# A change to a kernel

A Trainium2 kernel in Tile for eight cores. Each change is traced through the code before it is run; then its result is given, and at the end why.

## The inputs

From the reference program:

~~~python
D_MODEL = 2048
BATCH = 1
SEQ = 256
DEPTH = 2
HEAD_DIM = 128
BRANCH_HEADS = 4
BRANCH_WIDTH = BRANCH_HEADS * HEAD_DIM
N_BRANCH = 4
A_KV_HEADS = 2
A_HALF_WINDOW = 128
B_WIN_ROWS = 8
B_WIN_COLS = 16
C_PATTERNS = ((128, 1), (512, 4), (2048, 16))
C_GROUPS = len(C_PATTERNS)
C_KV_HEADS = BRANCH_HEADS
D_KV_HEADS = 2
GRID_W = 64
ROPE_THETA = 10000.0
Q_BLOCK = 128
NORM_EPS = 1e-6
F32 = jnp.float32
IN_SPLITS = (
    BRANCH_WIDTH, A_KV_HEADS * HEAD_DIM, A_KV_HEADS * HEAD_DIM, BRANCH_WIDTH,
    BRANCH_WIDTH, BRANCH_WIDTH, BRANCH_WIDTH, BRANCH_WIDTH,
    C_GROUPS * BRANCH_WIDTH, C_KV_HEADS * HEAD_DIM, C_KV_HEADS * HEAD_DIM, BRANCH_WIDTH,
    BRANCH_WIDTH, D_KV_HEADS * HEAD_DIM, D_KV_HEADS * HEAD_DIM, BRANCH_WIDTH,
    N_BRANCH * D_MODEL,
)
IN_WIDTH = sum(IN_SPLITS)
IN_OFFSETS = tuple(int(o) for o in np.cumsum(IN_SPLITS)[:-1])
kernel_name = 'hybrid_gated_four_mixer_encoder'
_drawn_inputs = setup_float32
def setup_float32(seed: int = 0) -> dict:
    key = jax.random.key(0)
    ks = jax.random.split(key, 11)
    nrm = jax.random.normal
    return {
        'x': nrm(ks[0], (BATCH, SEQ, D_MODEL), F32),
        'norm_g': 1.0 + 0.02 * nrm(ks[1], (DEPTH, D_MODEL), F32),
        'w_in': nrm(ks[2], (DEPTH, D_MODEL, IN_WIDTH), F32) * D_MODEL ** -0.5,
        'gate_b': 0.1 * nrm(ks[3], (DEPTH, N_BRANCH, D_MODEL), F32),
        'a_sink': 0.5 * nrm(ks[4], (DEPTH, BRANCH_HEADS), F32),
        'b_rpb': 0.1 * nrm(ks[5], (DEPTH, BRANCH_HEADS, 2 * B_WIN_ROWS - 1, 2 * B_WIN_COLS - 1), F32),
        'd_q_norm': 1.0 + 0.02 * nrm(ks[6], (DEPTH, HEAD_DIM), F32),
        'd_k_norm': 1.0 + 0.02 * nrm(ks[7], (DEPTH, HEAD_DIM), F32),
        'w_branch': nrm(ks[8], (DEPTH, N_BRANCH, BRANCH_WIDTH, D_MODEL), F32) * BRANCH_WIDTH ** -0.5,
        'w_out': nrm(ks[9], (DEPTH, D_MODEL, D_MODEL), F32) * D_MODEL ** -0.5,
        'final_norm_g': 1.0 + 0.02 * nrm(ks[10], (D_MODEL,), F32),
    }
def setup_float32(seed=0):
    import zlib
    import numpy as np
    out = dict(_drawn_inputs(seed))
    spreads = {}
    factors = {'norm_g': 8.0,
     'gate_b': 8.0,
     'a_sink': 8.0,
     'b_rpb': 6.749,
     'd_q_norm': 8.0,
     'd_k_norm': 8.0,
     'final_norm_g': 2.865}
    for name, (base, spread) in spreads.items():
        noise = np.random.default_rng([zlib.crc32(name.encode()), seed]).standard_normal(out[name].shape)
        drawn = base * np.exp(spread * noise) if base else spread * noise
        out[name] = __import__('jax').numpy.asarray(drawn.astype(out[name].dtype))
    for name, factor in factors.items():
        out[name] = (out[name] * factor).astype(out[name].dtype)
    return out
def setup_inputs():
    return {k: jnp.asarray(v).astype(jnp.bfloat16) for k, v in setup_float32(0).items()}
~~~

## The kernel

This version passes the check below. Parts that the changes do not touch are left out, as marked.

~~~python
import ml_dtypes
import numpy as np
import concourse.bass as bass
import concourse.tile as tile
from concourse import mybir
BF = mybir.dt.bfloat16
F16 = mybir.dt.float16
F32 = mybir.dt.float32
AF = mybir.ActivationFunctionType
ALU = mybir.AluOpType
AX = mybir.AxisListType
GROUP = [list(range(8))]
# ... lines 13 to 23 left out
def _tables():
# ... lines 25 to 50 left out
    cs = np.clip(t % 64 - 8, 0, 64 - 16)
    col = t % 64
# ... lines 53 to 79 left out
def kernel(tc, ins, outs):
    nc = tc.nc
    x, w_in = ins["x"], ins["w_in"]
    V, S, P, T, Q = nc.vector, nc.scalar, nc.gpsimd, nc.tensor, nc.sync
# ... lines 84 to 93 left out
    dd = Q.snap((pid // 6) * 6656)
    own = Q.snap(pid * 256)
    ctb = Q.snap(t128 + 3584)
    def pick(c_off, t2_off):
        return Q.snap(c_off * not2 + t2_off * is2)
    import contextlib
    with contextlib.ExitStack() as st:
        cst = st.enter_context(tc.sbuf_pool(name="cst", bufs=1))
        wpl = st.enter_context(tc.sbuf_pool(name="wpl", bufs=1))
        wk = st.enter_context(tc.sbuf_pool(name="wk", bufs=2))
        psp = st.enter_context(tc.psum_pool(name="psp", bufs=4))
        psa = st.enter_context(tc.psum_pool(name="psa", bufs=4))
        def pj(shape=(128, 256), dt=F32, name="pj"):
            t = psp.tile([128, 512], dt, name=name, tag="pj")
            return t[:, 0:256] if len(shape) == 2 else t[:].rearrange("p (a f) -> p a f", a=2)
        def pa(shape=(128, 512), dt=F32, name="pa"):
            return psa.tile(list(shape), dt, name=name, tag="pa")
        idb = cst.tile([128, 128], BF, name="idb")
        S.dma_start(out=idb[:], in_=eye_d[:, :])
        vg = cst.tile([16, 128], BF, name="vg")
        Q.dma_start(out=vg[:], in_=ins["norm_g"][0].rearrange("(k p) -> k p", p=128))
        ones = cst.tile([128, 128], F32, name="ones")
# ... lines 116 to 129 stand in the diff
        def pace(d):
            for other in ([loads[-2]] if len(loads) >= 2 else []) + ([gate_on[0]] if gate_on[0] is not None else []):
                tc.add_manual_dep(d.ins, other.ins.name,
                                  mybir.DependencyInfo(mybir.DependencyClass.Sync, mybir.DependencyReason.DATA),
                                  reason="pace")
            loads.append(d)
        def fetch(w, c, src, h, paced):
            d = Q.dma_start(out=w[:, h, :, c], in_=src.rearrange("(r e p) c -> e p r c", e=2, p=128)[h])
            if paced:
                pace(d)
        def load_unit(l, key, off, paced=True):
            w = wpl.tile([128, 2, 8, 128], BF, name=f"w{key}{l}", tag="wu", bufs=6)
            for e in range(2):
                fetch(w, slice(0, 128), w_in[l, :, bass.ds(off, 128)], e, paced)
            W[l, key] = w
        def load_pair(l, key, off, paced=True):
            w = wpl.tile([128, 2, 8, 256], BF, name=f"w{key}{l}", tag="wp", bufs=6)
            for e in range(2):
                fetch(w, slice(0, 256), w_in[l, :, bass.ds(off, 256)], e, paced)
            W[l, key] = w
        def load_two(l, key, off0, off1, paced=True):
            w = wpl.tile([128, 2, 8, 256], BF, name=f"w{key}{l}", tag="wp", bufs=6)
            for i, o in enumerate((off0, off1)):
                for e in range(2):
                    fetch(w, slice(i * 128, (i + 1) * 128), w_in[l, :, bass.ds(o, 128)], e, paced)
            W[l, key] = w
        offs = {}
        offs["q0"] = pick(ctb, dd + p128 * 2)
        offs["k0"] = pick(ctb + 1536, dd + p128 + 512)
        offs["q1"] = pick(ctb + 512, dd + p128 * 2 + 128)
        offs["q2"] = pick(ctb + 1024, t128 + 1536)
        offs["k1"] = pick(t128 + 3072, t128 + 2048)
        offs["v0"] = pick(ctb + 2048, dd + p128 + 768)
        offs["v1"] = pick(Q.snap(((pid % 4) // 2) * 6656) + p128 * 2 + 1152, t128 + 2560)
        offs["z"] = pick(ctb + 2560, dd + p128 * 2 + 1024)
        for n in range(4):
            offs["g", n] = Q.snap(own + (8192 + n * 2048))
        def load_w_rest(l):
            wb = wpl.tile([128, 16, 256], BF, name=f"wb{l}", tag="wp", bufs=6)
            wbv = ins["w_branch"][l].rearrange("n (m p) d -> p (n m) d", p=128)
            for e in range(2):
                pace(Q.dma_start(out=wb[:, e * 8:e * 8 + 8], in_=wbv[:, e * 8:e * 8 + 8]))
            W[l, "wb"] = wb
            wo = wpl.tile([128, 2, 8, 256], BF, name=f"wo{l}", tag="wp", bufs=6)
# ... lines 174 to 180 stand in the diff
        S.dma_start(out=vr[20:22, :], in_=ins["d_k_norm"][:, :])
        Q.dma_start(out=vr[16:18, :], in_=ins["norm_g"][1, bass.ds(own, 256)].rearrange("(k p) -> k p", p=128))
        load_unit(0, "k1", offs["k1"], False)
# ... lines 184 to 213 stand in the diff
        ones16 = cst.tile([128, 128], F16, name="ones16")
        V.memset(ones16[:], 256.0)
        idf = tab[:, 1280:1408]
        perm = [tab[:, 0:128], tab[:, 128:256]]
        idh = cst.tile([128, 128], F16, name="idh")
        V.tensor_copy(out=idh[:], in_=idf)
        idr = cst.tile([128, 128], BF, name="idr")
        V.tensor_copy(out=idr[:], in_=tab[:, 1416:1544])
        perm16 = cst.tile([128, 2, 128], F16, name="perm16")
        V.tensor_copy(out=perm16[:], in_=tab[:, 0:256].rearrange("p (a q) -> p a q", a=2))
        id5 = cst.tile([128, 128], F32, name="id5")
        P.tensor_scalar(id5[:], idf, 1.0 / 32, None, ALU.mult)
        col = lambda c: tab[:, 1408 + c:1409 + c]
        gbh = cst.tile([128, 16], F32, name="gbh")
        P.tensor_scalar(gbh[:], vc[:, 16:32], -1.0, None, ALU.mult)
        g1s = cst.tile([128, 2], F32, name="g1s")
        P.tensor_scalar(g1s[:], vc[:, 32:34], 1.0 / 16, None, ALU.mult)
        for key in ("q2",):
            load_unit(0, key, offs[key], False)
        load_two(0, "v", offs["v0"], offs["v1"], False)
        msk = cst.tile([128, 3, 2, 256], BF, name="msk")
        Q.dma_start(out=msk[:], in_=mask_d[bass.ds(pid, 1)].rearrange("o p s b k -> (o p) s b k"))
        rpb = ins["b_rpb"]
        bias = []
        for l in range(2):
            br = cst.tile([128, 2, 4, 64], BF, name=f"br{l}")
            for r in range(4):
                src = bass.AP(rpb.tensor if hasattr(rpb, "tensor") else rpb,
                              Q.snap((pid % 4) * 465 + (l * 1860 + (7 - r) * 31 + 15 - 63)),
                              [[1, 64], [31, 4], [1, 64]])
                Q.dma_start(out=br[(r % 2) * 64:(r % 2) * 64 + 64, r // 2], in_=src)
            bias.append(br)
        skr = cst.tile([128, 2, 2], BF, name="skr")
        Q.dma_start(out=skr[:], in_=bass.AP(ins["a_sink"].tensor if hasattr(ins["a_sink"], "tensor") else ins["a_sink"],
                                            Q.snap((pid % 2) * 2), [[0, 128], [4, 2], [1, 2]]))
        xo = cst.tile([128, 2, 256], BF, name="xo")
        Q.dma_start(out=xo[:], in_=xv[:, :, bass.ds(own, 256)])
        gfb = cst.tile([128, 256], BF, name="gfb")
        Q.dma_start(out=gfb[:], in_=ins["final_norm_g"][:].rearrange("(o d) -> o d", o=1).broadcast_to([128, 256]))
        load_unit(0, "z", offs["z"])
# ... lines 254 to 261 stand in the diff
        for l in range(2):
            sk = cst.tile([128, 3, 2], F32, name=f"sk{l}")
            V.memset(sk[:], NEG)
            for s in range(2):
                for b in range(2):
                    V.tensor_scalar(sk[:, s, b:b + 1], skr[:, l, s:s + 1], col(5), col(6), ALU.mult, ALU.add)
            nsk = cst.tile([128, 3, 2], F32, name=f"nsk{l}")
            V.tensor_scalar(nsk[:], sk[:], -1.0, None, ALU.mult)
            sink.append((sk, nsk))
            mb = cst.tile([128, 2, 256], BF, name=f"mb{l}")
            P.tensor_scalar(mb[:], bias[l][:].rearrange("p b j k -> p b (j k)"), col(7), None, ALU.mult)
            P.tensor_tensor(out=mb[:], in0=mb[:], in1=msk[:, 2], op=ALU.add)
            m2.append(mb)
            gq = cst.tile([128, 2], F32, name=f"gq{l}")
            for a, r in enumerate((34 + l, 36 + l)):
                V.tensor_scalar(gq[:, a:a + 1], vc[:, r:r + 1], col(3), col(4), ALU.mult, ALU.add)
            gp_ps = pa([128, 2], name="gp")
            T.matmul(gp_ps[:], lhsT=perm[0], rhs=gq[:], start=True, stop=True)
            gp = cst.tile([128, 2], F32, name=f"gpp{l}")
            V.tensor_copy(out=gp[:], in_=gp_ps[:])
            gqs.append((gq, gp))
# ... lines 283 to 289 left out
            tabs = cst.tile([128, 4, 256], F32, name=f"rt{l}", tag="rt")
# ... lines 291 to 295 left out
        xoT = cst.tile([128, 2, 256], BF, name="xoT")
        xog = cst.tile([128, 2, 256], F32, name="xog", tag="jx")
        def residual():
            xo_ps = pa([128, 2, 256], BF, name="xops")
            for eb in range(2):
                for b in range(2):
                    T.transpose(xo_ps[:, eb, b * 128:(b + 1) * 128], xo[:, b, eb * 128:(eb + 1) * 128], idb[:])
            V.tensor_copy(out=xoT[:], in_=xo_ps[:])
            for eb in range(2):
                P.tensor_scalar(xog[:, eb], xoT[:, eb], g1s[:, eb:eb + 1], None, ALU.mult)
        def make_rstd(ss, scale, l):
            ms = wk.tile([128, 2], F32, name=f"ms{l}", tag="ms_", bufs=1)
            V.tensor_scalar(ms[:], ss, 1.0 / (2048 * scale), EPS / scale, ALU.mult, ALU.add)
            dg = wk.tile([128, 2, 128], F32, name=f"dg{l}", tag="dg_", bufs=1)
            for b in range(2):
                V.tensor_scalar(dg[:, b], idf, ms[:, b:b + 1], None, ALU.mult)
            rp = pa([128, 256], name="rp")
            T.matmul(rp[:], lhsT=ones[:], rhs=dg[:].rearrange("p b q -> p (b q)"), start=True, stop=True)
            R = wk.tile([128, 256], F32, name=f"R{l}", tag="R_", bufs=1)
            S.activation(R[:], rp[:], AF.Ln)
            S.activation(R[:], R[:], AF.Exp, scale=-0.5)
            Ri = wk.tile([128, 256], F32, name=f"Ri{l}", tag="R2_", bufs=1)
            V.tensor_scalar(Ri[:], rp[:], col(1), None, ALU.mult)
            rc = wk.tile([128, 2], F32, name=f"rc{l}", tag="rc_", bufs=1)
            S.activation(rc[:], ms[:], AF.Ln)
            S.activation(rc[:], rc[:], AF.Exp, scale=-0.5)
            return rc, R, Ri
# ... lines 323 to 329 stand in the diff
            SD = F16 if l == 0 else BF
            one_ = ones16 if l == 0 else onesb
            order = [*range(0, 16, 2), *range(1, 16, 2)] if l == 0 else list(range(16))
            sk, nsk = sink[l]
            def part(ps, w, h, src, c0=0, lo=False):
                for k in order[8 * h:8 * h + 8]:
                    T.matmul(ps, lhsT=w[:, k % 2, k // 2, c0:c0 + 128], rhs=src(k), start=(k == order[0] and src is hT),
                             stop=(k == order[-1] and (src is hL or not lo)))
            def unit(ps, w, c0, lo=False):
                for h in range(2):
                    for src in ((hT, hL) if lo else (hT,)):
                        part(ps, w, h, src, c0, lo)
            def new():
                return pj([128, 256], name="u")
            def rope_a(ps, key, kind):
                U = wk.tile([128, 256], UD, name=f"U{key}", tag="U", bufs=3)
# ... lines 346 to 352 stand in the diff
                U, sq = us
                _, R, Ri = rstd()
                pp = pa([128, 512], name="pp")
                sel = 0 if kind < 2 else 1
                if kind < 2:
                    T.matmul(pp[:, 256:512], lhsT=one_[:], rhs=sq[:], start=True, stop=True)
                T.matmul(pp[:, 0:256], lhsT=perm[sel] if l == 0 else perm16[:, sel], rhs=U[:], start=True, stop=True)
                if kind < 2:
                    ct, sn = tq[l][:, 2 * kind], tq[l][:, 2 * kind + 1]
                    rf = wk.tile([128, 256], F32, name=f"rf{key}", tag="rf", bufs=2)
                    V.scalar_tensor_tensor(rf[:], pp[:, 256:512], col(0), Ri[:], ALU.mult, ALU.add)
                    S.activation(rf[:], rf[:], AF.Ln)
                    S.activation(rf[:], rf[:], AF.Exp, scale=-0.5)
# ... lines 366 to 368 left out
                t1 = wk.tile([128, 256], F32, name=f"t1{key}", tag="t1", bufs=2)
                t2 = wk.tile([128, 256], F32, name=f"t2{key}", tag="t2", bufs=2)
                P.tensor_tensor(out=t1[:], in0=U[:], in1=ct, op=ALU.mult)
                V.tensor_tensor(out=t2[:], in0=pp[:, 0:256], in1=sn, op=ALU.mult)
                V.tensor_tensor(out=t1[:], in0=t1[:], in1=t2[:], op=ALU.add)
                o = wk.tile([128, 256], QD, name=f"r{key}{l}", tag=f"r{key}", bufs=1)
                if other is None:
                    V.scalar_tensor_tensor(o[:], t1[:], scale, rf[:], ALU.mult, ALU.mult)
                else:
                    V.tensor_tensor(out=t1[:], in0=t1[:], in1=rf[:], op=ALU.mult)
                    V.scalar_tensor_tensor(o[:], t1[:], col(7), other[:], ALU.mult, ALU.add)
# ... lines 380 to 382 left out
            Pm = wk.tile([128, 3, 2, 256], F16, name=f"P{l}", tag="P", bufs=1)
            def scores(j, q, k):
                sp = pa([128, 2, 256], name="sp")
                mk = msk[:, j] if j < 2 else m2[l][:]
                for b in range(2):
                    T.matmul(sp[:, b], lhsT=(idb if j < 2 else idr)[:], rhs=mk[:, b], start=True, stop=False)
                    T.matmul(sp[:, b], lhsT=q[:, b * 128:(b + 1) * 128], rhs=k[:], start=False, stop=True)
                V.tensor_reduce(nm[:, j], sp[:], AX.X, ALU.max, negate=True)
                V.tensor_tensor(out=nm[:, j], in0=nm[:, j], in1=nsk[:, j], op=ALU.min)
                for b in range(2):
                    S.activation(Pm[:, j, b], sp[:, b], AF.Exp, bias=nm[:, j, b:b + 1], accum_out=ls[:, j, b:b + 1])
            zr = wk.tile([128, 3, 256], F32, name=f"zr{l}", tag="zr", bufs=1)
# ... lines 395 to 401 stand in the diff
            fv = wk.tile([128, 2, 128], F16, name=f"fv{l}", tag="fv", bufs=1)
            def vproj(b):
                rc = rstd()[0]
                ps = new()
                for k in order:
                    T.matmul(ps[:], lhsT=hB(k, b), rhs=W[l, "v"][:, k % 2, k // 2], start=(k == order[0]), stop=(k == order[-1]))
                S.activation(vv[:, b], ps[:].rearrange("p (s d) -> p s d", s=2), AF.Copy, scale=rc[:, b:b + 1])
# ... lines 409 to 421 stand in the diff
                gr = wk.tile([128, 2, 256], F32, name="gr", tag="gr", bufs=2)[:, :, 0:w_]
                V.tensor_tensor(out=gr, in0=ps[:, :, 0:w_], in1=rstd()[1][:, o_:o_ + w_].rearrange("p (o f) -> p o f", o=1).broadcast_to([128, 2, w_]), op=ALU.mult)
                for db in range(2):
                    c = l * 8 + n * 2 + db
                    S.activation(gr[:, db], gr[:, db], AF.Exp, scale=-1.0, bias=gbh[:, c:c + 1])
                return gr
            def gate_2(n, gr, b=None):
                V.tensor_scalar(gr, gr, 2.0 ** 60, None, ALU.min)
                S.activation(gr, gr, AF.Ln, bias=1.0)
                w_ = 256 if b is None else 128
# ... lines 432 to 449 stand in the diff
                            for k in order:
# ... lines 451 to 459 stand in the diff
                V.tensor_tensor(out=zr[:, 2], in0=pk1[:], in1=R[:], op=ALU.mult)
                ck = wk.tile([128, 256], F32, name="ck", tag="ck", bufs=1)
                S.activation(ck[:], rk0[:], AF.Copy, scale=col(2))
                pq2 = new()
                unit(pq2[:], W[l, "q2"], 0, lo)
                uq2 = rope_a(pq2, "q2", 2)
# ... lines 466 to 482 stand in the diff
                V.tensor_tensor(out=c1[:], in0=nm[:, 0], in1=nm[:, 1], op=ALU.min)
                V.tensor_tensor(out=c1[:], in0=c1[:], in1=nm[:, 2], op=ALU.min)
                e1 = wk.tile([128, 3, 2], F32, name=f"e1{l}", bufs=1)
                es = wk.tile([128, 3, 2], F32, name=f"es{l}", bufs=1)
                V.tensor_tensor(out=nM[:], in0=c1[:].rearrange("p (o b) -> p o b", o=1).broadcast_to([128, 3, 2]), in1=nm[:], op=ALU.subtract)
                S.activation(e1[:], nM[:], AF.Exp, scale=col(2))
# ... lines 489 to 496 left out
                V.tensor_tensor(out=LL[:], in0=ts[:].rearrange("p (o b) -> p o b", o=1).broadcast_to([128, 3, 2]), in1=tt[:], op=ALU.subtract)
                V.scalar_tensor_tensor(LL[:], LL[:], col(2), tt[:], ALU.mult, ALU.add)
                V.tensor_tensor(out=LL[:], in0=LL[:], in1=es[:], op=ALU.add)
                V.reciprocal(out=LL[:], in_=LL[:])
# ... lines 501 to 507 stand in the diff
                g1 = gate_mm(1, dbs=(0,))
                szT = pa([128, 256], name="szT")
                for b in range(2):
                    T.matmul(szT[:, b * 128:(b + 1) * 128], lhsT=szt[:, b], rhs=idh[:], start=True, stop=True)
                szc = wk.tile([128, 256], F32, name=f"szc{l}", tag="szc", bufs=1)
                S.activation(szc[:], szT[:], AF.Copy, scale=col(2))
                pts = []
                for j in range(3):
# ... lines 516 to 518 left out
                    pt = pa([128, 2, 256], name="pt")
                    for kb in range(2):
                        for b in range(2):
                            T.matmul(pt[:, kb, b * 128:(b + 1) * 128], lhsT=Pm[:, j, b, kb * 128:(kb + 1) * 128], rhs=D[:, b], start=True, stop=True)
# ... lines 523 to 525 left out
                    else:
                        S.activation(s_[:], pt[:], AF.Copy)
                    pts.append(s_)
                gate_mm(1, ps=g1, dbs=(1,))
                send1 = wk.tile([128, 3, 256], F16, name=f"send1{l}", tag="send1", bufs=1)
                for j in range(3):
                    yp = pa([128, 256], name="yp")
                    terms = [(vv[:, :, 0], 0), (fv, 1), (fv, 2)] if j == 0 else [(vv[:, :, j - 1], j)]
                    mms = [(t_, pi, kb) for (t_, pi) in terms for kb in range(2)]
                    for i_, (t_, pi, kb) in enumerate(mms):
                        T.matmul(yp[:], lhsT=t_[:, kb], rhs=pts[pi][:, kb], start=(i_ == 0), stop=(i_ == len(mms) - 1))
                    if j == 0:
                        V.scalar_tensor_tensor(send1[:, 0], yp[:], 1.0 / 32, sz0[:], ALU.mult, ALU.mult)
# ... lines 539 to 544 stand in the diff
            send2 = [wk.tile([128, 2, 128], F16, name=f"send2{b}{l}", tag=f"send2{b}", bufs=1) for b in range(2)]
            def yz(n, m, b):
                bs = slice(b * 128, (b + 1) * 128)
                if n == 2:
                    return ev1[:, m, 0, bs]
                if n == 1:
                    return yzb[:, m, 1, bs]
                r_ = (0 if n == 0 else 2) + m // 2
                return yzb[:, r_, 0, bs] if m % 2 else ev1[:, 4 + r_, 0, bs]
# ... lines 554 to 560 stand in the diff
                    out[n] = ps
                return out
            def branch_mul(b, n, ps):
                gate = tg[3, b][:] if n == 3 else tg[n, None][:, :, b * 128:(b + 1) * 128]
# ... lines 565 to 571 left out
            def branch(b, g3):
                gr3 = gate_1(3, g3, b)
                ps = branch_mm(b)
                a = branch_mul(b, 2, ps[2])
                c = branch_mul(b, 0, ps[0])
                gate_2(3, gr3, b)
                a = add(a, c)
                a = add(a, branch_mul(b, 1, ps[1]))
                add(a, branch_mul(b, 3, ps[3]), send2[b])
            with tc.manual_schedule(engines={mybir.EngineType.PE, mybir.EngineType.DVE}):
                gr1 = gate_1(1, g1)
                gate_2(1, gr1)
# ... lines 584 to 594 stand in the diff
            wo = W[l, "wo"]
            if l == 0:
                x1 = cst.tile([128, 2, 256], F32, name="x1")
                s3 = cst.tile([128, 2, 130], F32, name="s3")
                sp = pa([128, 2], name="ssp")
                for b in range(2):
                    bs = slice(b * 128, (b + 1) * 128)
                    ps = new()
                    for eb in range(2):
# ... lines 604 to 610 stand in the diff
                            d_ = V.scalar_tensor_tensor(s3[:, b, eb * 64:(eb + 1) * 64].bitcast(F16), ps[:, es_], g2s[:, eb:eb + 1], xog[:, eb, bs], ALU.mult, ALU.add)
                        return d_
# ... lines 613 to 619 stand in the diff
                        s3_end = message()
                    for eb in range(2):
                        T.matmul(sp[:, b:b + 1], lhsT=sqx[:, eb], rhs=ones[:, 0:1], start=(eb == 0), stop=(eb == 1))
                V.tensor_copy(out=s3[:, 1, 128:130], in_=sp[:])
                gate_on[0] = s3_end
                load_unit(1, "q2", offs["q2"])
                load_two(1, "v", offs["v0"], offs["v1"])
# ... lines 627 to 633 stand in the diff
                ps = new()
                for k in range(16):
                    T.matmul(ps[:], lhsT=ev2[b][:, k // 2, k % 2], rhs=wo[:, k % 2, k // 2], start=(k == 0), stop=(k == 15), skip_group_check=True)
                    if k == 0:
# ... lines 638 to 657 stand in the diff
            load_pair(1, f"g{n}", offs["g", n])
        load_w_rest(1)
        ev3h = ev3[:].bitcast(F16)
        r1 = []
        def rstd1():
            if not r1:
                ss1 = cst.tile([128, 2], F32, name="ss1")
# ... lines 665 to 675 stand in the diff
        ov = outs[0][0].rearrange("(b p) d -> p b d", p=128)
        for b in range(2):
            ev4h = ev4[b][:].bitcast(F16)
            ss2 = wk.tile([128, 1], F32, name="ss2", tag="ss2", bufs=2)
            rcf = wk.tile([128, 1], F32, name="rcf", tag="rcf", bufs=2)
            V.tensor_reduce(ss2[:], ev4[b][:, :, 128:129].rearrange("p r o -> p o r"), AX.X, ALU.add)
            S.activation(rcf[:], ss2[:], AF.Ln, scale=1.0 / (2048 * 256), bias=epsf[:])
# ... lines 683 to 690 stand in the diff
~~~

## The check

Each version is built for the chip and then run in the instruction-level simulator with its race detector on. The run must end, and the outputs must be finite and agree with the reference within bounds. A version can fail by a data race, a semaphore race, a deadlock, NaN or inf, wrong values, a read of memory that it has not written, or a refusal by the build. The simulator fills memory that was never written with NaN and refuses most reads of bytes that still belong to an earlier tile. Tile gives a tile its slot at its first write; tiles of one tag take their slots in the order in which the code first writes them, while other ready work may be reordered; a deadlock over slots is found when the kernel is built. The race detector takes semaphore waits and drains, with what follows from them, as order. Queue order serves between TensorE's matmuls and transposes, except in the row-tile case below; on another engine it does not order a compute instruction's write after an earlier compute instruction's read, whatever the distance. It also counts as data races, when nothing orders them, two engines on one PSUM bank and 32-partition quadrant, reads included; two matmuls from different row tiles of one tiling mode into one bank and quadrant; and two Pool instructions in which different Q7 cores both read or both write the same 16 partitions, the cores being counted from each operand's start partition. A wait on an engine's compute instruction covers its earlier compute instructions. Most reads of SBUF or PSUM bytes last written under another tensor's name are refused, padding included.

## Change 1, to the kernel above

~~~diff
--- before.py
+++ after.py
@@ -116,14 +116,9 @@
         onesb = cst.tile([128, 128], BF, name="onesb")
         V.memset(onesb[:], 1.0)
         V.memset(ones[:], 1.0)
-        warm = pj(name="warm")
-        for i in range(40):
-            T.matmul(warm[:, 0:128], lhsT=onesb[:], rhs=onesb[:], start=True, stop=True)
         vr = cst.tile([40, 128], BF, name="vr")
         xs = cst.tile([128, 2, 2048], BF, name="xs", tag="big8")
         xv = x[0].rearrange("(b p) d -> p b d", p=128)
-        for c in range(4):
-            Q.dma_start(out=xs[:, :, c * 512:(c + 1) * 512], in_=xv[:, :, c * 512:(c + 1) * 512])
         W = {}
         loads = []
         gate_on = [None]
@@ -174,7 +169,14 @@
             for e in range(2):
                 fetch(wo, slice(0, 256), ins["w_out"][l], e, True)
             W[l, "wo"] = wo
-        for key in ("q0", "k0", "q1"):
+        def load_x(c):
+            Q.dma_start(out=xs[:, :, c * 512:(c + 1) * 512], in_=xv[:, :, c * 512:(c + 1) * 512])
+        W[0, "q0"] = wpl.tile([128, 2, 8, 128], BF, name="wq00", tag="wu", bufs=6)
+        for h in range(2):
+            load_x(2 * h)
+            load_x(2 * h + 1)
+            fetch(W[0, "q0"], slice(0, 128), w_in[0, :, bass.ds(offs["q0"], 128)], h, False)
+        for key in ("k0", "q1"):
             load_unit(0, key, offs[key], False)
         S.dma_start(out=vr[0:16, :], in_=ins["gate_b"][:, :, :].rearrange("l n (b p) -> (l n b) p", p=128))
         S.dma_start(out=vr[18:20, :], in_=ins["d_q_norm"][:, :])
@@ -184,30 +186,35 @@
         tab = cst.tile([128, 1544], F32, name="tab")
         Q.dma_start(out=tab[:], in_=tab_d[bass.ds(pid, 1)].rearrange("o p w -> (o p) w"))
         vc = cst.tile([128, 40], F32, name="vc")
-        gT = pj(dt=BF, name="gT")[:, 0:16]
-        T.transpose(gT, vg[:], idb[0:16, 0:16])
-        g0c = cst.tile([128, 16], F32, name="g0c")
-        V.tensor_copy(out=g0c[:], in_=gT)
         hh = [cst.tile([128, 8, 256], F16, name=f"hh{i}", tag=f"hh{i}") for i in range(2)]
         hl = [cst.tile([128, 8, 256], F16, name=f"hl{i}", tag=f"hl{i}") for i in range(2)]
         ssq = cst.tile([128, 2], F32, name="ssq")
-        xts = []
-        for c in range(4):
-            xt = pa([128, 4, 256], BF, name="xt")
-            for kk in (0, 2, 1, 3):
-                for b in range(2):
-                    T.transpose(xt[:, kk, b * 128:(b + 1) * 128], xs[:, b, (c * 4 + kk) * 128:(c * 4 + kk + 1) * 128], idb[:])
-            xts.append(xt)
-        for k in (*range(0, 16, 2), *range(1, 16, 2)):
-            src = xts[k // 4][:, k % 4]
-            last = S.activation(hh[k // 8][:, k % 8], src, AF.Copy, scale=g0c[:, k:k + 1])
-            V.scalar_tensor_tensor(hl[k // 8][:, k % 8], src, g0c[:, k:k + 1], hh[k // 8][:, k % 8], ALU.mult, ALU.subtract)
-        for b in range(2):
-            jk = wk.tile([128, 2048], BF, name="jk", tag="ev20", bufs=1)
-            sq_ = S.activation(jk[:], xs[:, b], AF.Square, accum_out=ssq[:, b:b + 1])
-            tc.add_manual_dep(sq_.ins, last.ins.name,
-                              mybir.DependencyInfo(mybir.DependencyClass.Sync, mybir.DependencyReason.DATA),
-                              reason="after x^T")
+        XO = [0, 2, 4, 6, 1, 3, 5, 7]
+        def x_transpose(h):
+            out = []
+            for c in (2 * h, 2 * h + 1):
+                xt = pa([128, 4, 256], BF, name="xt")
+                for kk in (0, 2, 1, 3):
+                    for b in range(2):
+                        T.transpose(xt[:, kk, b * 128:(b + 1) * 128], xs[:, b, (c * 4 + kk) * 128:(c * 4 + kk + 1) * 128], idb[:])
+                if h == 0:
+                    warm(6)
+                out.append(xt)
+            return out
+        def x_split(h, xts):
+            for k in XO:
+                src, g = xts[k // 4][:, k % 4], g0c[:, 8 * h + k:8 * h + k + 1]
+                S.activation(hh[h][:, k], src, AF.Copy, scale=g)
+                V.scalar_tensor_tensor(hl[h][:, k], src, g, hh[h][:, k], ALU.mult, ALU.subtract)
+        g0c = cst.tile([128, 16], F32, name="g0c")
+        warm_ps = pj(name="warm")
+        def warm(n):
+            for i in range(n):
+                T.matmul(warm_ps[:, 0:128], lhsT=onesb[:], rhs=onesb[:], start=True, stop=True)
+        jk = wk.tile([128, 2048], BF, name="jk", tag="ev20", bufs=1)
+        def x_squares():
+            for b in range(2):
+                S.activation(jk[:], xs[:, b], AF.Square, accum_out=ssq[:, b:b + 1])
         vT = pa([128, 40], BF, name="vT")
         T.transpose(vT[:, 16:38], vr[0:22, :], idb[0:22, 0:22])
         V.tensor_copy(out=vc[:, 16:38], in_=vT[:, 16:38])
@@ -254,8 +261,6 @@
         for n in range(4):
             load_pair(0, f"g{n}", offs["g", n])
         load_w_rest(0)
-        for key in ("q0", "k0", "q1", "k1"):
-            load_unit(1, key, offs[key])
         sink = []
         m2 = []
         gqs = []
@@ -323,7 +328,7 @@
         def gather(cc, i, ev, send, pat):
             inc = cc.remote_dma_broadcast_einops(ev, send, remote_sem=cc.sems[i], repeat=pat)
             return lambda: cc.wait_inc(cc.sems[i], inc, acquire=[ev])
-        def layer(l, hT, hL, hB, rstd, xres, cc, ev1, ev2, evx):
+        def layer(l, hT, hL, hB, rstd, xres, exchange):
             lo = hL is not None
             QD = F32 if l == 0 else F16
             UD = F32 if l == 0 else F16
@@ -346,7 +351,7 @@
                 S.activation(U[:], ps[:], AF.Copy)
                 sq = None
                 if kind < 2:
-                    sq = wk.tile([128, 256], SD, name=f"sq{key}", tag="sq", bufs=2)
+                    sq = wk.tile([128, 256], SD, name=f"sq{key}", tag="sq", bufs=3)
                     S.activation(sq[:], ps[:], AF.Square, scale=1.0 / 16 if l == 0 else 1.0)
                 return U, sq
             def rope_b(us, key, kind, scale, other=None):
@@ -395,7 +400,7 @@
             tz = wk.tile([128, 3, 256], F32, name=f"tz{l}", tag="tz", bufs=1)
             def sigm(sl):
                 S.activation(tz[:, sl], zr[:, sl], AF.Exp, scale=-1.0)
-                P.tensor_scalar(tz[:, sl], tz[:, sl], 2.0 ** 60, None, ALU.min)
+                V.tensor_scalar(tz[:, sl], tz[:, sl], 2.0 ** 60, None, ALU.min)
                 S.activation(tz[:, sl], tz[:, sl], AF.Ln, bias=1.0)
                 S.activation(tz[:, sl], tz[:, sl], AF.Exp, scale=-1.0)
             vv = wk.tile([128, 2, 2, 128], F16, name=f"vv{l}", tag="vv", bufs=1)
@@ -409,13 +414,15 @@
                 V.tensor_scalar(zr[:, 1, b * 128:(b + 1) * 128], ps[:, 128:256], rc[:, b:b + 1], None, ALU.mult)
                 P.tensor_scalar(fv[:, b], vv[:, b, 0], col(2), None, ALU.mult)
             tg = {}
+            marks = {}
             def gate_mm(n, b=None, ps=None, dbs=(0, 1)):
                 ps = pj([128, 2, 256], name="g") if ps is None else ps
                 for db in dbs:
                     for k in order:
                         lw = W[l, f"g{n}"][:, k % 2, k // 2, db * 128:(db + 1) * 128]
                         out = ps[:, db] if b is None else ps[:, db, 0:128]
-                        T.matmul(out, lhsT=lw, rhs=hT(k) if b is None else hB(k, b), start=(k == order[0]), stop=(k == order[-1]))
+                        d_ = T.matmul(out, lhsT=lw, rhs=hT(k) if b is None else hB(k, b), start=(k == order[0]), stop=(k == order[-1]))
+                        marks.setdefault((n, b, db), d_)
                 return ps
             def gate_1(n, ps, b=None):
                 w_, o_ = (256, 0) if b is None else (128, b * 128)
@@ -432,18 +439,35 @@
                 t_ = wk.tile([128, 2, w_], F32, name=f"tg{n}{b}", tag=f"tg{n}{b or 0}", bufs=1)
                 S.activation(t_[:], gr, AF.Exp, scale=-1.0)
                 tg[n, b] = t_
-            PE_ = {mybir.EngineType.PE}
-            with tc.manual_schedule(engines=PE_):
-                pq0, pk0, pq1, pk1 = new(), new(), new(), new()
+            ENG = {mybir.EngineType.PE, mybir.EngineType.DVE, mybir.EngineType.Activation}
+            with tc.manual_schedule(engines=ENG):
+                pq0, pk0, pq1 = new(), new(), new()
                 if l == 0:
-                    for ps, key, h, src in ((pq0, "q0", 0, hT), (pq0, "q0", 0, hL), (pq0, "q0", 1, hT), (pk0, "k0", 0, hT), (pk0, "k0", 0, hL),
-                                            (pq0, "q0", 1, hL), (pk0, "k0", 1, hT), (pk0, "k0", 1, hL)):
-                        part(ps[:], W[l, key], h, src, 0, True)
+                    warm(24)
+                    gT = warm_ps[:, 128:136].bitcast(BF)
+                    T.transpose(gT, vg[:], idb[0:16, 0:16])
+                    V.tensor_copy(out=g0c[:], in_=gT)
+                    x_split(0, x_transpose(0))
+                    def group(ps, key, g):
+                        for src in (hT, hL):
+                            for k in GR[g]:
+                                T.matmul(ps[:], lhsT=W[l, key][:, k % 2, k // 2], rhs=src(k), start=(k == 0 and src is hT), stop=(k == 15 and src is hL))
+                    GR = [[0, 2, 4, 6], [8, 10, 12, 14], [1, 3, 5, 7], [9, 11, 13, 15]]
+                    group(pq0, "q0", 0)
+                    x_split(1, x_transpose(1))
+                    for g in range(1, 4):
+                        group(pq0, "q0", g)
+                    x_squares()
                     uq0 = rope_a(pq0, "q0", 0)
+                    for g in range(4):
+                        group(pk0, "k0", g)
                     uk0 = rope_a(pk0, "k0", 1)
                     unit(pq1[:], W[l, "q1"], 0, lo)
+                    uq1 = rope_a(pq1, "q1", 0)
+                    pk1 = new()
                     unit(pk1[:], W[l, "k1"], 0, lo)
                 else:
+                    pk1 = new()
                     four = [(pq0, "q0"), (pk0, "k0"), (pq1, "q1"), (pk1, "k1")]
                     for b in range(2):
                         for ps, key in four:
@@ -451,9 +475,9 @@
                                 T.matmul(ps[:, b * 128:(b + 1) * 128], lhsT=W[l, key][:, k % 2, k // 2], rhs=hB(k, b), start=(k == 0), stop=(k == 15))
                     uq0 = rope_a(pq0, "q0", 0)
                     uk0 = rope_a(pk0, "k0", 1)
+                    uq1 = rope_a(pq1, "q1", 0)
                 rq0 = rope_b(uq0, "q0", 0, SCALE)
                 rk0 = rope_b(uk0, "k0", 1, 1.0)
-                uq1 = rope_a(pq1, "q1", 0)
                 rq1 = rope_b(uq1, "q1", 0, SCALE)
                 uk1 = rope_a(pk1, "k1", 2)
                 R = rstd()[1]
@@ -466,17 +490,18 @@
                 vproj(0)
                 scores(0, rq0, rk0)
                 rk1 = rope_b(uk1, "k1", 2, 1.0, ck)
+                vproj(1)
                 scores(1, rq1, rk0)
+                sigm(slice(1, 3))
                 rq2 = rope_b(uq2, "q2", 2, SCALE)
-                vproj(1)
                 pz = new()
                 unit(pz[:], W[l, "z"], 0)
-                scores(2, rq2, rk1)
-                sigm(slice(1, 3))
                 szt = wk.tile([128, 2, 128], F16, name=f"szt{l}", tag="szt", bufs=1)
                 P.tensor_tensor(out=szt[:].rearrange("p b d -> p (b d)"), in0=zr[:, 1], in1=tz[:, 1], op=ALU.mult)
                 szx = wk.tile([128, 256], F32, name=f"szx{l}", tag="szx", bufs=1)
-                V.scalar_tensor_tensor(szx[:], zr[:, 2], col(2), tz[:, 2], ALU.mult, ALU.mult)
+                P.tensor_tensor(out=szx[:], in0=zr[:, 2], in1=tz[:, 2], op=ALU.mult)
+                P.tensor_scalar(szx[:], szx[:], col(2), None, ALU.mult)
+                scores(2, rq2, rk1)
                 g0 = gate_mm(0)
                 nM = wk.tile([128, 3, 2], F32, name=f"nM{l}", bufs=1)
                 c1 = wk.tile([128, 2], F32, name=f"c1{l}", bufs=1)
@@ -501,7 +526,7 @@
                 V.tensor_tensor(out=LL[:], in0=LL[:], in1=e1[:], op=ALU.mult)
                 V.tensor_tensor(out=zr[:, 0], in0=pz[:], in1=R[:], op=ALU.mult)
                 sigm(slice(0, 1))
-                sz0 = wk.tile([128, 256], F32, name=f"sz0{l}", tag="sq", bufs=2)
+                sz0 = wk.tile([128, 256], F32, name=f"sz0{l}", tag="ck", bufs=1)
                 P.tensor_tensor(out=sz0[:], in0=zr[:, 0], in1=tz[:, 0], op=ALU.mult)
                 if l == 0:
                     residual()
@@ -539,6 +564,7 @@
                     else:
                         V.scalar_tensor_tensor(send1[:, j], yp[:], nc32[:], (szc if j == 1 else szx)[:], ALU.mult, ALU.add)
                 gate_2(0, gate_1(0, g0))
+                cc, ev1, ev2, evx = exchange()
                 gather(cc, 0, ev1[:], send1[:], "R p a f -> S p R a f")()
             yzb = wk.tile([128, 4, 2, 256], F16, name=f"yzb{l}", tag="yzb", bufs=1)
             wb = W[l, "wb"]
@@ -554,7 +580,7 @@
             def branch_mm(b):
                 out = {}
                 for n in (2, 0, 1, 3):
-                    ps = pj([128, 2, 256], name="br")[:, :, 0:128]
+                    ps = (pa([128, 2, 256], name="br") if n in (2, 0) else pj([128, 2, 256], name="br"))[:, :, 0:128]
                     for db in range(2):
                         for m in range(4):
                             T.matmul(ps[:, db], lhsT=wb[:, n * 4 + m, db * 128:(db + 1) * 128], rhs=yz(n, m, b), start=(m == 0), stop=(m == 3))
@@ -584,11 +610,21 @@
                 g2 = gate_mm(2)
                 g3 = gate_mm(3, 0)
                 gr2 = gate_1(2, g2)
-                V.tensor_tensor(out=yzb[:], in0=ev1[:, 4:8, 1:3], in1=ev1[:, 0:4, 1:3], op=ALU.mult)
                 gate_2(2, gr2)
+                if l == 0:
+                    gate_on[0] = marks[2, None, 1]
+                    for key in ("q0", "k0"):
+                        load_unit(1, key, offs[key])
+                for b, e in ((0, V), (1, P)):
+                    bs = slice(b * 128, (b + 1) * 128)
+                    e.tensor_tensor(out=yzb[:, :, :, bs], in0=ev1[:, 4:8, 1:3, bs], in1=ev1[:, 0:4, 1:3, bs], op=ALU.mult)
                 branch(0, g3)
                 wait_a = gather(cc, 1, ev2[0][:], send2[0][:], "R p a f -> S p R a f")
-                branch(1, gate_mm(3, 1))
+                g3 = gate_mm(3, 1)
+                if l == 0:
+                    gate_on[0] = marks[3, 1, 1]
+                    load_unit(1, "q1", offs["q1"])
+                branch(1, g3)
                 wait_b = gather(cc, 2, ev2[1][:], send2[1][:], "R p a f -> S p R a f")
                 wait_a()
                 wait_b()
@@ -604,7 +640,10 @@
                         es_ = slice(eb * 128, (eb + 1) * 128)
                         for r in range(8):
                             for db in range(2):
-                                T.matmul(ps[:, es_], lhsT=wo[:, db, r, es_], rhs=ev2[b][:, r, db], start=(r == 0 and db == 0), stop=(r == 7 and db == 1))
+                                d_ = T.matmul(ps[:, es_], lhsT=wo[:, db, r, es_], rhs=ev2[b][:, r, db], start=(r == 0 and db == 0), stop=(r == 7 and db == 1))
+                    if b == 1:
+                        gate_on[0] = d_
+                        load_unit(1, "k1", offs["k1"])
                     def message():
                         for eb in range(2):
                             es_ = slice(eb * 128, (eb + 1) * 128)
@@ -613,7 +652,7 @@
                     if b == 0:
                         message()
                         wait_a = gather(cc, 3, evx[:, 0, :, 0:128], s3[:, 0, 0:128], "R p f -> S p R f")
-                    sqx = wk.tile([128, 2, 128], F32, name=f"sqx{b}", tag="sq", bufs=2)
+                    sqx = wk.tile([128, 2, 128], F32, name=f"sqx{b}", tag="t1", bufs=2)
                     V.scalar_tensor_tensor(x1[:, :, bs], ps[:].rearrange("p (a q) -> p a q", a=2), 32.0, xres[:, :, bs], ALU.mult, ALU.add)
                     S.activation(sqx[:], x1[:, :, bs], AF.Square)
                     if b == 1:
@@ -627,7 +666,7 @@
                 wait_b = gather(cc, 4, evx[:, 1], s3[:, 1], "R p f -> S p R f")
                 wait_a()
                 wait_b()
-                return x1
+                return x1, evx
             s4 = [cst.tile([128, 129], F32, name=f"s4{b}") for b in range(2)]
             waits = []
             for b in range(2):
@@ -638,20 +677,35 @@
                         for eb in range(2):
                             T.matmul(ps[:, eb * 128:(eb + 1) * 128], lhsT=xres[:, eb, b * 128:(b + 1) * 128], rhs=id5[:], start=False, stop=False, skip_group_check=True)
                 jq = wk.tile([128, 256], F32, name="jq", tag="gm", bufs=3)
-                S.activation(jq[:], ps[:], AF.Square, scale=32.0, accum_out=s4[b][:, 128:129])
+                s4s = wk.tile([128, 1], F32, name="s4s", tag="s4s", bufs=2)
+                S.activation(jq[:], ps[:], AF.Square, scale=32.0, accum_out=s4s[:])
                 V.scalar_tensor_tensor(s4[b][:].bitcast(F16)[:, 0:256], ps[:], 2.0, gfb[:], ALU.mult, ALU.mult)
+                V.tensor_copy(out=s4[b][:, 128:129], in_=s4s[:])
                 waits.append(gather(cc, 3 + b, evx[b][:], s4[b][:], "R p f -> S p R f"))
             for w_ in waits:
                 w_()
-        r0 = make_rstd(ssq[:], 1.0, 0)
+            return evx
+        r0 = []
+        def rstd0():
+            if not r0:
+                r0.append(make_rstd(ssq[:], 1.0, 0))
+            return r0[0]
         def bufs12(l):
             return (wk.tile([128, 8, 3, 256], F16, name=f"ev1{l}", tag="ev1", bufs=1),
                     [wk.tile([128, 8, 2, 128], F16, name=f"ev2{b}{l}", tag=f"ev2{b}", bufs=1) for b in range(2)])
-        ev1, ev2 = bufs12(0)
-        ev3 = cst.tile([128, 2, 8, 130], F32, name="ev3", tag="big8")
-        with tc.collective(replica_groups=GROUP, shared_outs=[ev1[:], ev2[0][:], ev2[1][:], ev3[:]], sems=5) as cc:
-            x1 = layer(0, lambda k: hh[k // 8][:, k % 8], lambda k: hl[k // 8][:, k % 8],
-                       lambda k, b: hh[k // 8][:, k % 8, b * 128:(b + 1) * 128], lambda: r0, xoT, cc, ev1, ev2, ev3)
+        def exchange(l, stack):
+            ev1, ev2 = bufs12(l)
+            if l == 0:
+                evx = cst.tile([128, 2, 8, 130], F32, name="ev3", tag="big8")
+                last = [evx[:]]
+            else:
+                evx = [cst.tile([128, 8, 129], F32, name=f"ev4{b}", tag=f"hl{b}") for b in range(2)]
+                last = [e[:] for e in evx]
+            cc = stack.enter_context(tc.collective(replica_groups=GROUP, shared_outs=[ev1[:], ev2[0][:], ev2[1][:], *last], sems=5))
+            return cc, ev1, ev2, evx
+        with contextlib.ExitStack() as cs:
+            x1, ev3 = layer(0, lambda k: hh[k // 8][:, k % 8], lambda k: hl[k // 8][:, k % 8],
+                            lambda k, b: hh[k // 8][:, k % 8, b * 128:(b + 1) * 128], rstd0, xoT, lambda: exchange(0, cs))
         tq[1] = rope_tables(1)
         load_unit(1, "z", offs["z"])
         for n in range(4):
@@ -665,11 +719,9 @@
                 V.tensor_reduce(ss1[:], ev3[:, 1, :, 128:130].rearrange("p r b -> p b r"), AX.X, ALU.add)
                 r1.append(make_rstd(ss1[:], 256.0, 1))
             return r1[0]
-        ev1, ev2 = bufs12(1)
-        ev4 = [cst.tile([128, 8, 129], F32, name=f"ev4{b}", tag=f"hl{b}") for b in range(2)]
-        with tc.collective(replica_groups=GROUP, shared_outs=[ev1[:], ev2[0][:], ev2[1][:], ev4[0][:], ev4[1][:]], sems=5) as cc:
-            layer(1, lambda k: ev3h[:, :, k // 2, (k % 2) * 128:(k % 2) * 128 + 128], None,
-                  lambda k, b: ev3h[:, b, k // 2, (k % 2) * 128:(k % 2) * 128 + 128], rstd1, x1, cc, ev1, ev2, ev4)
+        with contextlib.ExitStack() as cs:
+            ev4 = layer(1, lambda k: ev3h[:, :, k // 2, (k % 2) * 128:(k % 2) * 128 + 128], None,
+                        lambda k, b: ev3h[:, b, k // 2, (k % 2) * 128:(k % 2) * 128 + 128], rstd1, x1, lambda: exchange(1, cs))
         ob = cst.tile([128, 2, 2048], BF, name="ob", tag="big8")
         epsf = cst.tile([128, 1], F32, name="epsf")
         V.memset(epsf[:], EPS / 256)
@@ -683,8 +735,6 @@
             S.activation(rcf[:], rcf[:], AF.Exp, scale=-0.5)
             for h in range(2):
                 c = h * 1024
-                V.tensor_scalar(ob[:, b, c:c + 512].rearrange("p (r f) -> p r f", f=256), ev4h[:, 4 * h:4 * h + 2, 0:256], rcf[:], None, ALU.mult)
-                V.tensor_scalar(ob[:, b, c + 512:c + 640], ev4h[:, 4 * h + 2, 0:128], rcf[:], None, ALU.mult)
-                S.activation(ob[:, b, c + 640:c + 768], ev4h[:, 4 * h + 2, 128:256], AF.Copy, scale=rcf[:])
+                V.tensor_scalar(ob[:, b, c:c + 768].rearrange("p (r f) -> p r f", f=256), ev4h[:, 4 * h:4 * h + 3, 0:256], rcf[:], None, ALU.mult)
                 S.activation(ob[:, b, c + 768:c + 1024], ev4h[:, 4 * h + 3, 0:256], AF.Copy, scale=rcf[:])
                 Q.dma_start(out=ov[:, b, c:c + 1024], in_=ob[:, b, c:c + 1024])
~~~

### Trace

1. Diff in order.
 - The old `warm` loop and `xs` loads are removed; `load_x` interleaves the x chunks with the two halves of `W[0, "q0"]` (tag `wu`).
 - x transposes, splits and squares become helpers called in `layer`; `gT` moves into columns 128:136 of `warm_ps` (tag `pj`); `jk` becomes one tile (tag `ev20`).
 - Layer 1 loads of q0, k0, q1, k1 move into layer 0, gated by matmuls.
 - `layer` takes `exchange`, which opens the collective just before the first gather.
 - `sq` gets 3 buffers, `sz0` goes to `ck`, `sqx` to `t1`; one min goes Pool to Vector, `szx` Vector to Pool.
 - The manual schedule covers PE, DVE and Activation; pk1, uq1, vproj(1), sigm and scores(2) are reordered.
 - `branch_mm` takes two banks from `pa`; `yzb` is split over V and P.
 - `s4s` carries the accumulator; rstd0 is lazy; the output scaling is merged.

2. Loads. `load_x(2 * h)`, `load_x(2 * h + 1)`: h=0 gives columns 0:1024, h=1 gives 1024:2048, so all 2048 are written. `fetch(..., h, False)` writes `w[:, h]` for h=0,1, both halves. `xs`, `offs` and `fetch` all exist by then. Nothing unpaced enters `loads`, as before.

3. Is `gT` safe in the warm bank? `warm_ps[:, 128:136].bitcast(BF)` is 8 fp32 words, thus [128,16] bf16, matching the transpose of `vg` [16,128]. The Trainium skill's PSUM page says a transpose of 2-byte elements writes aligned word pairs: 16 elements from a 4-byte boundary land correctly. The 24 warm matmuls precede it on PE and touch columns 0:128. Afterwards `V.tensor_copy(out=g0c[:], in_=gT)` reads the bank while `warm(6)` in `x_transpose(0)` writes it with start=True. Both are views of one tile, and Tile serializes same-bank accesses of two engines within a tensor, so the warm matmul waits for the copy. Start clears bits, not data. Both transposes and matmuls start at row 0, so no second row tile arises.

4. x halves. For h=0: c=0,1; `xts[k // 4][:, k % 4]` is block 8h+k. k=0 reads xt0 slot 0; k=6 reads xt1 slot 2; h=1, k=7 reads c=3, kk=3, block 15, scale `g0c[:, 15]`. `hh[h][:, k]` agrees with the reader `hh[k // 8][:, k % 8]`. `g0c` is written earlier in the block, and no printed line reads it before that.

5. `group`. g=0: k=0,2,4,6 with hT then hL; start only at k=0, hT. These read `hh[0]`, written by x_split(0). g=1 reads blocks 8 to 14, after x_split(1) in code. g=3 ends at k=15, hL, with stop. Each k occurs once per source. The x^T transposes go to `pa`, so pq0's open group has its bank alone. For pk0 the same four groups run start to stop.

6. Can the `pj` slots deadlock under three engines in code order? First writes: warm, pq0, pk0, pq1 fill four. pk1 needs warm's slot: its last accesses, the g0c copy and the final warm(6), lie earlier in code. pq2 takes pq0's slot after rope_a(pq0); vproj(0) takes pk0's after rope_a(pk0); vproj(1) takes pq1's after rope_a(q1), now placed earlier; pz takes pk1's, whose readers precede pq2. g0 takes pq2's. g1 comes after the read of pz. Every release precedes its claimant, so code order is a valid schedule.

7. `pa`. The transposes now come after `vT` and the two `gp` tiles; all of those are read earlier in code. Two xt, then x_split(0) reads them, then two more. In `branch_mm` tiles for n=2 and 0 come from `pa`, n=1 and 3 from `pj`: 2 and 2, while g3 has already been read by `gate_1(3, g3, b)`. On branch(1), branch(0)'s readers come first. It closes.

8. SBUF rotation. U has 3: uq0, uk0, uq1; uk1 claims uq0's after `rq0 = rope_b(uq0...)`. sq has 3: all are live together before rope_b; 2-byte slots of 512 bytes, three make 1536 against two of 1024, so space shrinks. `ck` is last read in rope_b(k1), before `sz0`; `sz0` is read at send1[:, 0], before layer 1's ck. `sqx` in `t1` is 1024 bytes, and the layer's t1 uses are over. `s4s` adds a tiny tile.

9. Squares and rstd. `x_squares` fills `ssq` before the first `rstd()` in rope_b(uq0). `jk` is overwritten on the second pass: a write after write that Tile tracks. ev20 of layer 0 comes after, 4096 bytes like jk. Is `ev3` (`big8`) clear of xs? It is made at `exchange()`, after the last read of xs.

10. Reordered head part. `sigm(slice(1, 3))` reads zr[:,1], written by vproj(0) and vproj(1), both now earlier, and zr[:,2], written before. `szx` on Pool: SBUF operands, fp32 [P,1] scalar, same partitions in place, so each Q7 core reads its own output; the product is the old one reassociated. scores(2) still precedes the reads of nm[:,2].

11. Loads for layer 1. `marks[2, None, 1]` comes from gate_mm(2), `marks[3, 1, 1]` from gate_mm(3, 1), both called just before. Each DMA of q0, k0, q1 and k1 waits for an earlier matmul, so no cycle forms. The `wu` sequence stays q0,k0,q1,k1,q2,z twice through six slots; each layer 1 tile replaces one whose last matmul is earlier in code. `gate_on[0] = d_` in the wo loop uses the last matmul of b=1.

12. Collective. `cc, ev1, ev2, evx = exchange()` precedes every use of the four names; yz and gathers come later. Do remote writes reach ev1 too early? The tiles are still in `shared_outs` and the opening still precedes the first gather. Semaphores 0 to 4 are each used once per layer, and the ExitStack closes at the old place. Layer 1's ev4 takes hl0 and hl1, dead since layer 0. Opening inside `manual_schedule` and closing outside is new; no printed line shows the builder's treatment, and nothing printed objects.

13. `yzb` halves: ranges 0:128 and 128:256 are disjoint, both after the wait with `acquire=[ev]`; Pool operands are SBUF with three free dimensions. PE reads follow both through Tile's tracking.

14. Tail. `s4s` is copied to column 128, disjoint from fp16 columns 0:256 (words 0:128); the send follows the copy. Output: 768 columns from rows 4h..4h+2, 256 from row 4h+3, a full 1024. `layer` returns `x1, evx` or `evx`, matching both callers.

15. Weighing: no certain fault was found. The riskiest new access is `gT` inside the warm bank, closed by Tile's same-bank serialization within `warm_ps`. Remaining doubt is the collective opened inside the scheduling block. The forecast is a pass.

Verdict before the run: it passes the check (chance of passing: 77 in 100).

### Result

The version passed the check.

## Why change 1 passed

A near version deadlocked:

~~~text
concourse.bass_interp.DeadlockException: Deadlock detected!
Tile ev3_267 (needed by I-269, InstRemoteDMABroadcastHostgenTriggerAnt from kernel.py::696) is waiting for a slot of tag 'big8' of pool 'cst' (bufs=1); all of that tag's slots are held by xs_121.
Tile rt1_1255 (needed by I-1256, InstTensorScalarPtr from kernel.py::297) is waiting for a slot of tag 'rt' of pool 'cst' (bufs=1); all of that tag's slots are held by rt0_257.
Tile wo0_214 (needed by I-215, InstDMACopy from kernel.py::132) is waiting for a slot of tag 'wp' of pool 'wpl' (bufs=6); all of that tag's slots are held by wb0_211, wg00_199, wg10_202, wg20_205, wg30_208, wv0_173.
[cut]
~~~

From that version to this one (the hunks that bear on the fault; 3 others are left out):

~~~diff
--- before.py
+++ after.py
@@ -329,5 +329,5 @@
             inc = cc.remote_dma_broadcast_einops(ev, send, remote_sem=cc.sems[i], repeat=pat)
             return lambda: cc.wait_inc(cc.sems[i], inc, acquire=[ev])
-        def layer(l, hT, hL, hB, rstd, xres, cc, ev1, ev2, evx):
+        def layer(l, hT, hL, hB, rstd, xres, exchange):
             lo = hL is not None
             QD = F32 if l == 0 else F16
@@ -565,4 +565,5 @@
                         V.scalar_tensor_tensor(send1[:, j], yp[:], nc32[:], (szc if j == 1 else szx)[:], ALU.mult, ALU.add)
                 gate_2(0, gate_1(0, g0))
+                cc, ev1, ev2, evx = exchange()
                 gather(cc, 0, ev1[:], send1[:], "R p a f -> S p R a f")()
             yzb = wk.tile([128, 4, 2, 256], F16, name=f"yzb{l}", tag="yzb", bufs=1)
@@ -692,9 +694,17 @@
             return (wk.tile([128, 8, 3, 256], F16, name=f"ev1{l}", tag="ev1", bufs=1),
                     [wk.tile([128, 8, 2, 128], F16, name=f"ev2{b}{l}", tag=f"ev2{b}", bufs=1) for b in range(2)])
-        ev1, ev2 = bufs12(0)
-        ev3 = cst.tile([128, 2, 8, 130], F32, name="ev3", tag="big8")
-        with tc.collective(replica_groups=GROUP, shared_outs=[ev1[:], ev2[0][:], ev2[1][:], ev3[:]], sems=5) as cc:
-            x1 = layer(0, lambda k: hh[k // 8][:, k % 8], lambda k: hl[k // 8][:, k % 8],
-                       lambda k, b: hh[k // 8][:, k % 8, b * 128:(b + 1) * 128], rstd0, xoT, cc, ev1, ev2, ev3)
+        def exchange(l, stack):
+            ev1, ev2 = bufs12(l)
+            if l == 0:
+                evx = cst.tile([128, 2, 8, 130], F32, name="ev3", tag="big8")
+                last = [evx[:]]
+            else:
+                evx = [cst.tile([128, 8, 129], F32, name=f"ev4{b}", tag=f"hl{b}") for b in range(2)]
+                last = [e[:] for e in evx]
+            cc = stack.enter_context(tc.collective(replica_groups=GROUP, shared_outs=[ev1[:], ev2[0][:], ev2[1][:], *last], sems=5))
+            return cc, ev1, ev2, evx
+        with contextlib.ExitStack() as cs:
+            x1, ev3 = layer(0, lambda k: hh[k // 8][:, k % 8], lambda k: hl[k // 8][:, k % 8],
+                            lambda k, b: hh[k // 8][:, k % 8, b * 128:(b + 1) * 128], rstd0, xoT, lambda: exchange(0, cs))
         tq[1] = rope_tables(1)
         load_unit(1, "z", offs["z"])
~~~

The easiest place to break is tag `big8` with one slot: `xs` and then `ev3`. Change 1 moves the `xs` readers (`x_transpose`, `x_squares`) inside `layer`, and opens the collective that shares `ev3` later as well.

`cc, ev1, ev2, evx = exchange()` does that. It stands at the end of the first `manual_schedule` block, just before the first `gather`, so every `xs` reader comes earlier in code.

The near version made `ev3` and opened `tc.collective(...)` before calling `layer`. Its message says `ev3_267`, needed by I-269, a remote-DMA broadcast trigger, waits for the `big8` slot held by `xs_121`. The last `xs` readers were only traced later, inside `layer`.

Likely the circle closes through tag `ev20`, also with one slot. `ev2[0]`, shared at the opening, is then ahead of `jk`; `x_squares` writes `jk` while reading `xs`, so `xs` cannot be released. The printed message does not list `jk`, and its end is cut. The waits on `rt1` and `wo0` look like followers of the stall.

The deciding rule comes from the check and the message: slots go out at first write, in code order within a tag, and a slot is freed only after all its readers. The build stopped, so nothing reached a chip.

The trace in hindsight. The forecast was right. Step 9 decided it: `ev3` is made at `exchange()`, after the last read of `xs`, and the layer 0 tile of `ev20` comes after `jk`. Those are the orders that the near version lost. Recounting supports the trace: `jk` and `ev2[0]` are 4096 bytes each, three `sq` slots take 1536 bytes against 2048 before, and four `pj` slots serve `warm`, `pq0`, `pk0`, `pq1` before `pk1`. Step 12 left open how the builder treats a collective opened inside `manual_schedule` and closed outside; the pass settles that for the builder and simulator. Its question about early remote writes was answered only from `shared_outs` and the order in code, and chip behaviour there was not run.

To carry over. When readers of a one-slot tile move into a function, check that any collective whose `shared_outs` reuse that tile's tag, or the tag of a scratch tile those readers write, is opened after them in code.
